# A change to a kernel

A Trainium2 kernel in Tile for eight cores. Each change is traced through the code before it is run; then its result is given, and at the end why.

## The inputs

From the reference program:

~~~python
D_MODEL = 1024
BATCH = 1
SEQ = 1024
DEPTH = 1
PLE_DIM = 256
D_FF = 2816
HG_HEADS = 8
HG_DK = 128
HG_DV = 128
HG_WIDTH = HG_HEADS * HG_DK
HG_VWIDTH = HG_HEADS * HG_DV
CHUNK = 64
POOL_WINDOWS = (2, 4, 8, 16)
POOL_GROUPS = 4
POOL_CH = 128
POOL_WIDTH = POOL_GROUPS * POOL_CH
IN_SIZES = (HG_WIDTH, HG_WIDTH, HG_VWIDTH, HG_VWIDTH, POOL_WIDTH, D_MODEL, D_MODEL)
IN_COLS = HG_WIDTH * 2 + HG_VWIDTH * 2 + POOL_WIDTH + 2 * D_MODEL
EPS = 1e-6
kernel_name = "hybrid_hgrn2_pool_macaron_block"
_drawn_inputs = setup_float32
def setup_float32(seed: int = 0) -> dict:
    key = jax.random.key(0)
    ks = jax.random.split(key, 26)
    L = DEPTH
    return {
        "x": jax.random.normal(ks[0], (BATCH, SEQ, D_MODEL), jnp.float32),
        "p": jax.random.normal(ks[1], (DEPTH, BATCH, SEQ, PLE_DIM), jnp.float32),
        "ffn1_norm": _gain(ks[2], (L, D_MODEL)),
        "ffn1_w1": _normal(ks[3], (L, D_MODEL, D_FF), D_MODEL),
        "ffn1_w3": _normal(ks[4], (L, D_MODEL, D_FF), D_MODEL),
        "ffn1_w2": _normal(ks[5], (L, D_FF, D_MODEL), D_FF),
        "mix_norm": _gain(ks[6], (L, D_MODEL)),
        "w_in": _normal(ks[7], (L, D_MODEL, IN_COLS), D_MODEL),
        "hgrn_lb": 0.1 * jax.random.normal(ks[8], (L + 1, HG_WIDTH), jnp.float32),
        "hgrn_onorm": _gain(ks[9], (L, HG_VWIDTH)),
        "w_branch_a": _normal(ks[10], (L, HG_VWIDTH, D_MODEL), HG_VWIDTH),
        "pool_w": _normal(ks[11], (L, POOL_GROUPS, POOL_CH, POOL_CH), POOL_CH),
        "pool_scale": _gain(ks[12], (L, POOL_WIDTH)),
        "w_branch_b": _normal(ks[13], (L, POOL_WIDTH, D_MODEL), POOL_WIDTH),
        "w_out": _normal(ks[14], (L, D_MODEL, D_MODEL), D_MODEL),
        "ffn2_norm": _gain(ks[15], (L, D_MODEL)),
        "ffn2_w1": _normal(ks[16], (L, D_MODEL, D_FF), D_MODEL),
        "ffn2_w3": _normal(ks[17], (L, D_MODEL, D_FF), D_MODEL),
        "ffn2_w2": _normal(ks[18], (L, D_FF, D_MODEL), D_FF),
        "ple_norm": _gain(ks[19], (L, D_MODEL)),
        "ple_w_gate": _normal(ks[20], (L, D_MODEL, D_MODEL), D_MODEL),
        "ple_w_proj": _normal(ks[21], (L, PLE_DIM, D_MODEL), PLE_DIM),
        "ple_post_norm": _gain(ks[22], (L, D_MODEL)),
        "final_norm": _gain(ks[23], (D_MODEL,)),
    }
def setup_float32(seed=0):
    import zlib
    import numpy as np
    out = dict(_drawn_inputs(seed))
    spreads = {}
    factors = {'ffn1_norm': 6.679,
     'mix_norm': 4.826,
     'hgrn_lb': 8.0,
     'hgrn_onorm': 99.517,
     'pool_scale': 79.926,
     'ffn2_norm': 27.494,
     'ple_norm': 200.0,
     'ple_post_norm': 200.0,
     'final_norm': 24.628}
    for name, (base, spread) in spreads.items():
        noise = np.random.default_rng([zlib.crc32(name.encode()), seed]).standard_normal(out[name].shape)
        drawn = base * np.exp(spread * noise) if base else spread * noise
        out[name] = __import__('jax').numpy.asarray(drawn.astype(out[name].dtype))
    for name, factor in factors.items():
        out[name] = (out[name] * factor).astype(out[name].dtype)
    return out
def setup_inputs():
    return {k: jnp.asarray(v).astype(jnp.bfloat16) for k, v in setup_float32(0).items()}
~~~

## The kernel

This version passes the check below. Parts that the changes do not touch are left out, as marked.

~~~python
import numpy as np
import ml_dtypes
import concourse.bass as bass
from concourse import mybir
from concourse.libnrt import PhysicalAddress
from concourse.replica_groups import get_dma_mask_from_physical, logical_to_physical_core_id
from concourse.kernels.custom_comms.operand import DstId, remote_transfer
BF = mybir.dt.bfloat16
F32 = mybir.dt.float32
ACT = mybir.ActivationFunctionType
OP = mybir.AluOpType
P = 128
EPS = 1e-6
GROUP = [list(range(8))]
NFF = 11
WINDOWS = (2, 4, 8, 16)
def input_shard_spec():
    ab = ("core_a", "core_b")
    return {
        "x": (None, ab, None),
        "p": (None, None, ("core_a", "core_b", "hbm"), None),
        "ffn1_w1": (None, None, "hbm"),
# ... lines 23 to 35 left out
NM = 8
def _shared_consts():
    s = np.arange(P)[:, None]
    t = np.arange(P)[None, :]
    parts = [np.eye(P), s <= t]
    for b in (64, 32, 16):
        ref = (t // (2 * b)) * 2 * b + b - 1
        parts.append(np.where(t > ref, (s > ref) & (s <= t), (s > t) & (s <= ref)))
    ref = (t // 16) * 16 + 7
    parts.append(1.0 * ((s > ref) & (s <= t)) - 1.0 * ((s > t) & (s <= ref)))
    parts.append(s > t)
    parts.append((s // 16 == t // 16) & (s <= t))
    return np.concatenate([np.asarray(a, np.float32) for a in parts], axis=1).astype(ml_dtypes.bfloat16)
NRANK = 6 * P + 3
# ... lines 50 to 66 left out
def kernel(tc, ins, outs):
    nc = tc.nc
    pe, act, dve, pool_e, sp = nc.tensor, nc.scalar, nc.vector, nc.gpsimd, nc.sync
    out = outs[0]
    cst_d = nc.inline_tensor(_shared_consts(), name="cst_tab")
    rk_d = nc.inline_tensor(_rank_consts(), name="rank_tab")
    ENG = mybir.EngineType
# ... lines 74 to 79 left out
    ):
        def K(name, shape, dt=BF, tag=None):
            return kp.tile(shape, dt, name=name, tag=tag or name)
        def lg(name, shape, dt=F32):
            return pb.tile(list(shape), dt, name=name, tag="lg")
        def sm(name, shape, dt=F32):
            return ps.tile(list(shape), dt, name=name, tag="sm")
        DEPTH = 3
        CLAMP = float(np.exp(80.0))
        def mm(o, l, r, start, stop):
            pe.matmul(o, lhsT=l, rhs=r, start=start, stop=stop)
# ... lines 91 to 93 left out
        xn = K("xn0", [P, 2, 1024], tag="xn")
        pool_e.dma_start(out=vec[:], in_=ins["ffn1_norm"][0].rearrange("(k c) -> k c", c=P))
        for c in range(2):
            for h in range(2):
# ... lines 98 to 105 left out
        SW = 4 * P + 4 + 32
# ... lines 107 to 110 left out
        def ld(out, in_):
            after, gate_on[0] = gate_on[0], None
            d = sp.dma_start(out=out, in_=in_)
            dep = lambda x: tc.add_manual_dep(d.ins, x.ins.name, mybir.DependencyInfo(
                mybir.DependencyClass.Sync, mybir.DependencyReason.DATA))
            if len(inflight) >= 6:
                dep(inflight[-(DEPTH if len(inflight) > 9 else 6)])
            if after is not None:
                dep(after)
            inflight.append(d)
        def bcast_row(dst, src):
            ld(dst, src.partition_broadcast(P).rearrange("q o c -> q (o c)"))
        lbr = K("lbr", [P, 2, 512], tag="qs")
        def small_loads():
            sp.dma_start(out=vec2[0:8, :], in_=ins["mix_norm"][0].rearrange("(k c) -> k c", c=P))
            sp.dma_start(out=vec2[8:16, :], in_=ins["ffn2_norm"][0].rearrange("(k c) -> k c", c=P))
            sp.dma_start(out=vec2[16:18, :], in_=ins["pool_scale"][0].rearrange("(k c) -> k c", c=P))
# ... lines 128 to 141 left out
        def load_down(n):
            a2 = ins["ffn%d_w2" % n][0]
            w2 = []
            for c in range(6):
                nk = 2 if c < 5 else 1
                t = K("w2_%d_%d" % (n, c), [P, nk, 1024], tag="w2_%d" % c)
                ld(t[:], a2[c * 256:c * 256 + nk * P, :].rearrange("(k p) c -> p k c", p=P))
                w2.append(t)
            return w2
# ... lines 151 to 159 left out
        def load_win(n, tags):
            w = 256 if n == "u" else 512
            cw = w // len(tags)
            ts = []
            for i, tag in enumerate(tags):
                t = K("win_%s%d" % (n, i), [P, 8, cw], tag=tag)
                step = 4 if cw == 512 else 8
                for kk in range(0, 8, step):
                    ld(t[:, kk:kk + step, :], wi[kk * P:(kk + step) * P, bass.ds(hb * w + (off[n] + i * cw), cw)].rearrange("(k p) c -> p k c", p=P))
                ts.append(t)
            return ts
        pool_e.memset(cst[:, 0, :], 0.0)
        pool_e.affine_select(out=cst[:, 0, :], in_=cst[:, 0, :], pattern=[[-1, P]], compare_op=OP.not_equal,
                             fill=1.0, base=0, channel_multiplier=1)
        onB = K("onB", [P, 512])
        win = {"f": load_win("f", ["win_f"])}
        ident = cst[:, 0, :]
        CP, CLEV, CD, CS, MSK = 1, slice(1, 5), 5, 6, 7
# ... lines 178 to 188 left out
        S = K("S", [P, 8, P])
# ... lines 190 to 194 left out
        dve.memset(S[:, 4:8], 0.0)
        onec, mhalf = st[:, 13:14], st[:, 14:15]
        act.activation(st[:, 12:13], onec, ACT.Copy)
        def vbc(r0, n, w):
            return vecT[:, r0:r0 + n].unsqueeze(2).to_broadcast([P, n, w])
        def hs_(h):
            return slice(h * P, (h + 1) * P)
# ... lines 202 to 206 left out
        with cc_cm as cc:
            sem_i = [0]
            def next_sem():
                sem_i[0] += 1
                return cc.sems[sem_i[0] - 1]
            def swap(*pairs):
                sems = [next_sem() for _ in pairs]
                for arm in tc.SwitchCoreId([ENG.Pool], n=128):
                    pa = PhysicalAddress.from_phys(arm.pa.phys ^ 1)
                    for sem, (dst, src) in zip(sems, pairs):
                        cc.remote_dma_fused([remote_transfer(
                            dst_ids=[DstId(rid=pa.rid, pnc=pa.pnc)], dma_engine_mask=0xFFFF,
                            remote_sem=sem.sem, src=src, dst=dst)])
                for sem, (dst, src) in zip(sems, pairs):
                    cc.wait_inc(sem, 16, acquire=[dst])
            def gather(dsts, srcs):
                sems = [[next_sem() for _ in range(2)] for _ in srcs]
                for arm in tc.SwitchCoreId([ENG.Pool], n=256):
                    rank, parity = arm.logical % 8, arm.pa.node_id % 2
                    base = arm.logical % 128 - rank
                    phys = [logical_to_physical_core_id(base + r, parity) for r in range(8)]
                    assert phys[rank] % 128 == arm.pa.phys % 128
                    masks = [get_dma_mask_from_physical(phys[r] % 128, phys[0] % 128) for r in range(8)]
                    for (near, far), dst, src in zip(sems, dsts, srcs):
                        if rank:
                            pa = PhysicalAddress.from_phys(phys[0])
                            cc.remote_dma_fused([remote_transfer(
                                dst_ids=[DstId(rid=pa.rid, pnc=pa.pnc)], dma_engine_mask=masks[rank],
                                remote_sem=(near if rank < 4 else far).sem, src=src, dst=dst[:, rank - 1, :])])
                        else:
                            cc.wait_inc(near, sum(m.bit_count() for m in masks[1:4]), acquire=[dst[:, 0:3, :]])
                            cc.wait_inc(far, sum(m.bit_count() for m in masks[4:]), acquire=[dst[:, 3:7, :]])
            def rpow(dst, mean):
                dve.tensor_scalar(dst, mean, EPS, None, OP.add)
                n = dst.shape[-1]
                pool_e.tensor_tensor(dst, dst, mhalf if n == 1 else mhalf.to_broadcast([P, n]), OP.pow)
            dgs = {}
            def r_diag(i, h):
                dg = wk.tile([P, 2, P], BF, name="dg", tag="dg")
                dve.tensor_scalar(dg[:, 0], ident, rcol[:, i, h:h + 1], None, OP.mult)
                dve.scalar_tensor_tensor(dg[:, 1], ident, rcol[:, i, h:h + 1], dg[:, 0], OP.mult, OP.subtract)
                dgs[h] = dg
            def r_bcast(h, rs):
                for n in range(2):
                    mm(rs[:, hs_(h)], onesf[:], dgs[h][:, n], n == 0, n == 1)
            def r_store(rs):
                act.activation(rbc[:, 0, :], rs[:, 0:256], ACT.Copy)
                act.activation(rbc[:, 1, :], rs[:, 0:256], ACT.Copy, scale=0.5)
# ... lines 255 to 258 left out
            def sq_x(h, c):
                sq = wk.tile([P, 512], BF, name="sqx", tag="sq3")
                act.activation(sq[:], xn[:, h, c * 512:(c + 1) * 512], ACT.Square, scale=1.0 / 32,
                               accum_out=st[:, h * 2 + c:h * 2 + c + 1])
# ... lines 263 to 287 left out
            def up_mm(w1, w3, m, pp, hs, which=(0, 1), ks=range(8), first=True, last=7):
                c = min(m // 2, 4)
                o = (m - 2 * c) * P
                for i in which:
                    w = (w1, w3)[i]
                    for k in ks:
                        mm(pp[:, i, hs], w[c][:, k, o:o + P], hT[:, k, hs], first and k == 0, k == last)
            pend = []
            def up_flush():
                while pend:
                    m, ab, sl, gT = pend.pop(0)
                    dve.tensor_tensor(gT[:, m, :], ab[:, 1, :], sl[:], OP.mult)
            def up_evac(m, pp, gT):
                ab = wk.tile([P, 2, 256], F32, name="ab", tag="ab")
                dve.tensor_tensor(ab[:], pp[:], rbc[:], OP.mult)
                sl = wk.tile([P, 256], F32, name="sl", tag="sl")
                act.activation(sl[:], ab[:, 0, :], ACT.Silu)
                up_flush()
                pend.append((m, ab, sl, gT))
            def new_pp():
                return sm("up", [P, 2, 256])
            ALL = slice(0, 256)
# ... lines 310 to 337 left out
            def send(acc, h, ch, snd, scale):
                cs = slice(ch * 4, ch * 4 + 4)
                sent[0] = act.activation(snd[:, h, cs, :], acc[:], ACT.Copy, scale=scale)
                if ch == 1:
                    swap(*[(r_x1[h * 2 + c][:], snd[:, h, c * 4:c * 4 + 4, :]) for c in range(2)])
            def keep(acc, h, ch, resid, xres, scale):
                cs = slice(ch * 4, ch * 4 + 4)
                if scale == 1.0:
                    dve.tensor_tensor(xres[:, h, cs, :], acc[:], resid[:, h, cs, :], OP.add)
                else:
                    dve.scalar_tensor_tensor(xres[:, h, cs, :], acc[:], scale, resid[:, h, cs, :], OP.mult, OP.add)
            sqs = {}
            sent = [None]
            def take(h, ch, xres, g0, add=True, n_act=0, square=True):
# ... lines 352 to 359 left out
                sq = wk.tile([P, 4, P], BF, name="nsq", tag="nsq")
# ... lines 361 to 363 left out
            def ss_mm(h, rs):
                for ch in range(2):
                    for d in range(4):
                        mm(rs[:, 256 + h:257 + h], sqs[h, ch][:, d, :], oneb[:], ch == 0 and d == 0, ch == 1 and d == 3)
            snd = K("snd1", [P, 2, 8, P], tag="xn")
            def down(h):
                def part(acc, ch, ms):
                    for d in range(4):
                        ds = slice((ch * 4 + d) * P, (ch * 4 + d + 1) * P)
                        for m in ms:
                            mm(acc[:, d, :], w2[m // 2][:, m % 2, ds], gT[:, m, hs_(h)], m == 0 and d == 0, m == NFF - 1 and d == 3)
# ... lines 375 to 410 left out
            def nat(w, h, n):
                t = sm("nat", [P, n])
                for k in range(8):
                    mm(t[:], hT[:, k, hs_(h)], w[:, k, :], k == 0, k == 7)
                return t
            rs = lg("rs", (P, 512))
            def r_col(i, h, rs):
                rpow(rcol[:, i, h:h + 1], rs[:, 256 + h:257 + h])
# ... lines 419 to 469 left out
            ES = K("ES", [P, 2, 512])
            kn = K("kn", [P, 2, 512])
            ke = K("ke", [P, 2, 512])
            E = K("E", [P, 8, 4, P], tag="win_f")
            Ep = K("Ep", [P, 2, 8, P], tag="w2_0")
            tot = K("tot", [P, 8], F32)
            UA = K("UA", [P, 4, P], F32, tag="UA")
            stt = K("stt", [P, SW])
            def sums():
                act.activation(kn[:], lf[:], ACT.Exp)
                dve.tensor_scalar(kn[:], kn[:], -1.0, 1.0, OP.mult, OP.add)
                for h in range(2):
                    sp_ = sm("sfx", [P, 512])
                    mm(sp_[:], cst[:, CS, :], lf[:, h], True, True)
                    act.activation(ES[:, h], sp_[:], ACT.Exp)
                    dve.tensor_tensor(ke[:, h], kn[:, h], ES[:, h], OP.mult)
                totp = sm("totp", [P, 8])
                for n in range(8):
                    mm(totp[:, n:n + 1], lf[:, n // 4, (n % 4) * P:(n % 4 + 1) * P], cst[:, CP, P - 1:P], True, True)
                act.activation(tot[:], totp[:], ACT.Exp)
# ... lines 490 to 493 left out
            def r05(n):
                return rbc[:, 1:2, :].to_broadcast([P, n, 256])
# ... lines 496 to 500 left out
            def dmat(h, e):
                dp = sm("dp", [P, 4, P])
                mm(dp[:], lf[:, h, e * P:(e + 1) * P], cst[:, CLEV, :], True, True)
                act.activation(E[:, h * 4 + e], dp[:], ACT.Exp)
            def ddiag(h):
                dp = sm("dp", [P, 4, P])
                for e in range(4):
                    mm(dp[:, e, :], lf[:, h, e * P:(e + 1) * P], cst[:, CD, :], True, True)
                for i, sgn in enumerate((1.0, -1.0)):
                    act.activation(Ep[:, i, h * 4:h * 4 + 4, :], dp[:], ACT.Exp, scale=sgn)
# ... lines 511 to 562 left out
            def og_mm(h, cols=range(2)):
                if h not in ogps:
                    ogps[h] = sm("ogp", [P, 512])
                for c in cols:
                    for k in range(8):
                        mm(ogps[h][:, c * 256:(c + 1) * 256], hT[:, k, hs_(h)], win["og"][c][:, k, :], k == 0, k == 7)
            def og_act(h):
                act.activation(tog[:, h], ogps[h][:], ACT.Tanh, scale=rh[:, h:h + 1])
                act.activation(sog[:, h], ogps[h][:], ACT.Copy, scale=rh[:, h:h + 1])
            def og_pool(h):
                pool_e.tensor_tensor(sog[:, h], sog[:, h], onB[:], OP.mult)
            def og_dve(h):
                dve.scalar_tensor_tensor(sog[:, h], tog[:, h], 1.0, sog[:, h], OP.add, OP.mult)
            hb_pool, hb_dve = [e_.partition_id() % 2 for e_ in (pool_e, dve)]
            pst_p, pst_d, pst_t = [
                r_st[:].rearrange("p (j h) c -> p h j c", h=2)[:, bass.ds(b_, 1)].rearrange("p o j c -> p (o j) c")
# ... lines 579 to 587 left out
            def state_coefs():
                pool_e.tensor_tensor(tmp[:], pst_p[:, 0:3, 512:516], actB[:, 0], OP.mult)
                pool_e.tensor_tensor(tmp[:], tmp[:], actB[:, 1], OP.add)
                pool_e.tensor_tensor(cf[:, 1, :], actB[:, 0, 1, :], tmp[:, 2, :], OP.mult)
                pool_e.tensor_tensor(cf[:, 0, :], actB[:, 0, 0, :], tmp[:, 2, :], OP.mult)
                pool_e.tensor_tensor(cf[:, 0, :], cf[:, 0, :], tmp[:, 1, :], OP.mult)
                pool_e.tensor_tensor(*bcl(1, pst_p))
            dmat(1, 1)
            og_mm(0, range(1))
# ... lines 597 to 604 left out
            KQ = [KQ01[:, 0], KQ01[:, 1], K("KQ2", [P, 8, P], tag="w2_5")[:]]
# ... lines 606 to 624 left out
            def gate_mul(t):
                for c in range(2):
                    dve.tensor_tensor(xga[:, c].rearrange("p (a b) -> p a b", a=2), t[c][:], r05(2), OP.mult)
            def gate_tanh(dst):
                for c in range(2):
                    act.activation(dst[:, c * 2:c * 2 + 2, :].rearrange("p a b -> p (a b)"), xga[:, c], ACT.Tanh)
# ... lines 631 to 665 left out
            for h in range(2):
                o_ps = lg("o_ps", (P, 4, P))
                ops.append(o_ps)
                for e in range(4):
# ... lines 670 to 672 left out
                    mm(o_ps[:, e, :], qt[:, h * 4 + e, :], (S0b if h == 0 else Sm)[:, e, :], False, True)
            pool_e.tensor_tensor(hl[:], pst_p[:, 0:3, 516:548], prev[:].unsqueeze(2).to_broadcast([P, 3, 32]), OP.mult)
            for jj in (1, 2):
                pool_e.tensor_tensor(hl[:, 0], hl[:, 0], hl[:, jj], OP.add)
            pool_e.tensor_tensor(pl[:, :, 0:16], pl[:, :, 0:16], hl[:, 0].rearrange("p (g t) -> p g t", g=2), OP.add)
            og_pool(1)
            for h in range(2):
                og_dve(h)
            def head_norm(h):
                for e in range(4):
                    sq = wk.tile([P, P], BF, name="osq", tag="osq")
                    act.activation(sq[:], ops[h][:, e, :], ACT.Square, scale=128.0 ** -0.5, accum_out=so[:, h, e:e + 1])
                rpow(so[:, h], so[:, h])
            otps = {}
            def head_out(h):
                for e in range(4):
                    dve.scalar_tensor_tensor(og[:, h, e, :], ops[h][:, e, :], so[:, h, e:e + 1], sog[:, h, e * P:(e + 1) * P], OP.mult, OP.mult)
            def head_send(h):
                otp = sm("otp", [P, 4, P], BF)
                for e in range(4):
                    pe.transpose(otp[:, e, :], og[:, h, e, :], ident)
                dve.tensor_copy(osnd[:, h], otp[:])
                swap((r_o[:, h], osnd[:, h]))
            def mix():
                mp = sm("mix", [P, 2, 256])
                for g in range(2):
                    mm(mp[:, g, :], pw[:, g, :], pl[:, g, :], True, True)
                for g in range(2):
                    sent[0] = act.activation(osm[:, g, :], mp[:, g, :], ACT.Copy, scale=vecT[:, 24 + g:25 + g])
                swap((r_m[:], osm[:]))
# ... lines 703 to 726 left out
            gate_mul(gbp)
            gate_tanh(sgb)
            t2 = K("t2", [P, 4, 256], F32, tag="w2_3")
            yb = [sm("yb", [P, 2, 256]) for _ in range(2)]
            for c in range(4):
                cs = hs_(c)
                for k in range(4):
                    mm(yb[c // 2][:, c % 2, :], wb[:, k, cs], osm[:, k, :] if k < 2 else r_m[:, k - 2, :], k == 0, k == 3)
            for c in range(4):
                dve.scalar_tensor_tensor(t2[:, c, :], sgb[:, c, :], 1.0, yb[c // 2][:, c % 2, :], OP.add, OP.mult)
            ya = [lg("ya", (P, 4, P)) for _ in range(2)]
            def ya_mm(h, src, k0, cs=range(4)):
                for c in cs:
                    for k in range(4):
                        mm(ya[h][:, c, :], wa[:, k0 + k, hs_(c)], src[:, h, k, :], (k0, c, k) == (0, 0, 0), (k0, c, k) == (4, 3, 3))
            def y_out(h):
                t1 = wk.tile([P, 4, P], F32, name="ty1", tag="ab")
                dve.scalar_tensor_tensor(t1[:], sga[:, :, hs_(h)], 1.0, ya[h][:], OP.add, OP.mult)
                dve.tensor_tensor(yT[:, :, hs_(h)], t1[:], t2[:, :, hs_(h)], OP.add)
            ya_mm(0, osnd, 0)
            ya_mm(1, osnd, 0, range(2))
            ya_mm(0, r_o, 4)
            y_out(0)
            ya_mm(1, osnd, 0, range(2, 4))
            ya_mm(1, r_o, 4)
            y_out(1)
            ep = []
            def ep_mm(n, ks):
                if n == len(ep):
                    ep.append(sm("ep", [P, 512]))
                for k in ks:
                    mm(ep[n][:], pT[:, k, :], wp[:, k, n * 512:(n + 1) * 512], k == 0, k == 1)
            def wout(h):
                accs = [sm("acc", [P, 4, P]) for _ in range(2)]
                def part(ch, ks):
                    for k in ks:
                        for d in range(4):
                            mm(accs[ch][:, d, :], wo[:, k, (ch * 4 + d) * P:(ch * 4 + d + 1) * P], yT[:, k, hs_(h)], k == 0 and d == 0, k == 3 and d == 3)
                for ch in range(2):
                    part(ch, range(4))
                    send(accs[ch], h, ch, snd2, 0.5)
                    if h == 0:
                        keep(accs[ch], 0, ch, x1, x2, 0.5)
                    else:
                        take(0, ch, x2, 16, n_act=1, square=False)
                        if ch == 1:
                            for c in range(2):
                                keep(accs[c], 1, c, x1, x2, 0.5)
            wout(0)
            wout(1)
            gate_on[0] = sent[0]
            for t, l in zip((w1n, w3n), load_up(2, (2, 3, 4))):
                t.extend(l)
            w2n = load_down(2)
            bcast_row(gpost[:], ins["ple_post_norm"][0:1, :])
            bcast_row(gple[:], ins["ple_norm"][0:1, :])
            bcast_row(gfin[:], ins["final_norm"].rearrange("(o c) -> o c", o=1))
            for ch in range(2):
                act.activation(sqs[0, ch][:], x2[:, 0, ch * 4:ch * 4 + 4, :], ACT.Square)
            ev = K("ev", [P, 1024], tag="kT")
            for n in range(2):
                ep_mm(n, range(2))
            ex = K("ex", [P, 1024], F32, tag="win_v")
            for n in range(2):
                act.activation(ex[:, n * 512:(n + 1) * 512], ep[n][:], ACT.Copy)
            x2b = K("x2b", [P, 2, 8, P], tag="xT")
            gT = K("gT2", [P, NFF, 256], tag="gT")
            NS = 4
            pps = [lg("up", (P, 2, 256)) if m == 2 else new_pp() for m in range(NS)]
            rs = lg("rs", (P, 512))
            for ch in range(2):
                take(1, ch, x2, 16, n_act=1)
            for h in range(2):
                for ks in (range(4), (5, 6, 7, 4)):
                    for m in range(3):
                        up_mm(w1n, w3n, m, pps[m], hs_(h), (0,), ks, last=4)
                for m in range(NS):
                    up_mm(w1n, w3n, m, pps[m], hs_(h), (1,) if m < 3 else (0, 1))
                    if m == 1:
                        ss_mm(h, rs)
                        r_col(2, h, rs)
                        r_diag(2, h)
            pps.append(new_pp())
            for h in range(2):
                r_bcast(h, rs)
            r_store(rs)
            up_mm(w1n, w3n, NS, pps[NS], ALL)
            for m in range(NS + 1):
                up_evac(m, pps[m], gT)
            for m in range(NS + 1, NFF):
                pp = new_pp()
                up_mm(w1n, w3n, m, pp, ALL)
                up_evac(m, pp, gT)
                if m == 5:
                    for n in range(2):
                        sq = wk.tile([P, 512], BF, name="sqe", tag="sq3")
                        act.activation(sq[:], ex[:, n * 512:(n + 1) * 512], ACT.Square, scale=1.0 / 32, accum_out=st[:, 9 + n:10 + n])
                if m == 6:
                    dve.tensor_tensor(st[:, 6:7], st[:, 9:10], st[:, 10:11], OP.add)
                    rpow(st[:, 8:9], st[:, 6:7])
                if m == 7:
                    dve.tensor_scalar(st[:, 8:9], st[:, 8:9], 0.5, None, OP.mult)
                if m in (8, 9):
                    act.activation(x2b[:, m - 8], x2[:, m - 8], ACT.Copy)
            up_flush()
            dve.scalar_tensor_tensor(ev[:], ex[:], st[:, 8:9], gpost[:], OP.mult, OP.mult)
            wg = []
            for i in range(4):
                t = K("wg%d" % i, [P, 8, 256], tag=("w1_0", "w3_0", "w1_1", "w3_1")[i])
                ld(t[:], ins["ple_w_gate"][0][:, i * 256:(i + 1) * 256].rearrange("(k p) c -> p k c", p=P))
                wg.append(t)
            w2 = w2n
            osd = K("osd", [P, 2, 512], tag="sga")
            x3 = K("x3", [P, 1024], F32, tag="win_q")
            h3 = K("h3", [P, 1024], tag="qs")
            h3T = K("h3T", [P, 8, P], tag="kn")
            s3 = K("s3", [P, 8], F32)
            def down2(c0, w, other):
                tok = bass.ds(P - phb * P if other else phb * P, P)
                dp = sm("dn", [P, w])
                for m in range(NFF):
                    mm(dp[:], gT[:, m, tok], w2[m // 2][:, m % 2, c0:c0 + w], m == 0, other and m == NFF - 1)
                if not other:
                    x2v = x2b[:].rearrange("p h d t -> p d h t")
                    hsel = bass.ds(phb, 1)
                    n = w // P
                    for i in range(n):
                        mm(dp[:, i * P:(i + 1) * P], x2v[:, c0 // P + i, hsel, :].rearrange("p o t -> p (o t)"), ident, False, i == n - 1)
                return dp
            for n in range(2):
                dp = down2(n * 512, 512, True)
                act.activation(osd[:, n, :], dp[:], ACT.Copy)
                swap((r_x3[n], osd[:, n, :]))
            cuts = (0, 256, 512, 768, 896, 1024)
            qr = [slice(a, b) for a, b in zip(cuts, cuts[1:])]
            gp = [lg("gp", (P, 256)) if i < 2 else sm("gp", [P, qr[i].stop - qr[i].start]) for i in range(5)]
            def gate(i, ks):
                for k in ks:
                    w = wg[min(i, 3)][:, k, :]
                    mm(gp[i][:], h3T[:, k, :], w if i < 3 else w[:, hs_(i - 3)], k == 0, k == 7)
            def x3_q(q, dp):
                qs_ = slice(q * 256, (q + 1) * 256)
                dve.tensor_tensor(x3[:, qs_], dp[:], r_x3[q // 2][:, (q % 2) * 256:(q % 2) * 256 + 256], OP.add)
                dve.tensor_tensor(h3[:, qs_], x3[:, qs_], gple[:, qs_], OP.mult)
                sq = wk.tile([P, 512], BF, name="sq3", tag="sq3")
                act.activation(sq[:, 0:256], x3[:, qs_], ACT.Square, scale=1.0 / 16, accum_out=s3[:, q:q + 1])
            def tr_q(q):
                h3p = sm("h3p", [P, 2, P], BF)
                for d in range(2):
                    pe.transpose(h3p[:, d, :], h3[:, (q * 2 + d) * P:(q * 2 + d + 1) * P], ident)
                dve.tensor_copy(h3T[:, q * 2:q * 2 + 2, :], h3p[:])
            def x3e(n):
                ns = slice(n * 512, (n + 1) * 512)
                dve.tensor_tensor(x3[:, ns], x3[:, ns], ev[:, ns], OP.add)
            x3_q(0, down2(0, 256, False))
            x3_q(1, down2(256, 256, False))
            tr_q(0)
            x3_q(2, down2(512, 256, False))
            tr_q(1)
            x3_q(3, down2(768, 256, False))
            tr_q(2)
            dve.scalar_tensor_tensor(s3[:, 4:5], s3[:, 0:1], 4 * EPS, s3[:, 1:2], OP.add, OP.add)
            gate(0, range(4))
            gate(1, range(4))
            dve.scalar_tensor_tensor(s3[:, 5:6], s3[:, 4:5], s3[:, 2:3], s3[:, 3:4], OP.add, OP.add)
            pool_e.tensor_tensor(s3[:, 5:6], s3[:, 5:6], mhalf, OP.pow)
            tr_q(3)
            for ks in (range(4, 6), range(6, 8)):
                for i in range(2):
                    gate(i, ks)
            for i in range(2, 5):
                gate(i, range(8))
            x3e(0)
            x3e(1)
            x4 = K("x4", [P, 1024], F32, tag="x1")
            th = K("th", [P, 1024], tag="xn")
            xg = K("xg", [P, 1024], tag="win_v")
            s4 = K("s4", [P, 8], F32)
            def th_q(i):
                act.activation(th[:, qr[i]], gp[i][:], ACT.Tanh, scale=s3[:, 5:6])
            def sq_q(n, ns):
                sq = wk.tile([P, 512], BF, name="sq4", tag="sq3")
                act.activation(sq[:, 0:ns.stop - ns.start], x4[:, ns], ACT.Square, scale=1.0 / 32, accum_out=s4[:, n:n + 1])
            def xg_h(eng, n):
                n2 = slice(n * 512, (n + 1) * 512)
                eng.tensor_tensor(xg[:, n2], x4[:, n2], gfin[:, n2], OP.mult)
            def mul(i):
                dve.tensor_tensor(th[:, qr[i]], th[:, qr[i]], ev[:, qr[i]], OP.mult)
            def add(i):
                dve.tensor_tensor(x4[:, qr[i]], x3[:, qr[i]], th[:, qr[i]], OP.add)
            for i in range(3):
                th_q(i)
            mul(0)
            mul(1)
            add(0)
            sq_q(0, qr[0])
            add(1)
            xg_h(pool_e, 0)
            th_q(3)
            th_q(4)
            mul(2)
            add(2)
            mul(3)
            mul(4)
            add(3)
            add(4)
            sq_q(1, qr[1])
            sq_q(2, slice(512, 896))
            sq = wk.tile([P, 512], BF, name="sq4", tag="sq3")
            dve.scalar_tensor_tensor(sq[:, 0:P], x4[:, qr[4]], 1.0 / 1024, x4[:, qr[4]], OP.mult, OP.mult, accum_out=s4[:, 3:4])
            dve.scalar_tensor_tensor(s4[:, 4:5], s4[:, 3:4], EPS, s4[:, 0:1], OP.add, OP.add)
            dve.scalar_tensor_tensor(s4[:, 5:6], s4[:, 4:5], s4[:, 1:2], s4[:, 2:3], OP.add, OP.add)
            pool_e.tensor_tensor(s4[:, 5:6], s4[:, 5:6], mhalf, OP.pow)
            xg_h(dve, 1)
            res = K("res", [P, 2, 512], tag="yT")
            for n in range(2):
                ns = slice(n * 512, (n + 1) * 512)
                dve.tensor_scalar(res[:, n], xg[:, ns], s4[:, 5:6], None, OP.mult)
            gather([every[:, 0], every[:, 1]], [res[:, 0], res[:, 1]])
        with tc.If(pid == 0):
            for n in range(2):
                o = out[0, :, n * 512:(n + 1) * 512]
                sp.dma_start(out=o[0:P, :], in_=res[:, n])
            for n in range(2):
                o = out[0, :, n * 512:(n + 1) * 512]
                for a, b in ((1, 4), (4, 8)):
                    sp.dma_start(out=o[a * P:b * P, :].rearrange("(r p) f -> p r f", p=P), in_=every[:, n, a - 1:b - 1, :])
~~~

## The check

Each version is built for the chip and then run in the instruction-level simulator with its race detector on. The run must end, and the outputs must be finite and agree with the reference within bounds. A version can fail by a data race, a semaphore race, a deadlock, NaN or inf, wrong values, a read of memory that it has not written, or a refusal by the build. The simulator fills memory that was never written with NaN and refuses most reads of bytes that still belong to an earlier tile. Tile gives a tile its slot at its first write; tiles of one tag take their slots in the order in which the code first writes them, while other ready work may be reordered; a deadlock over slots is found when the kernel is built.

## Change 1, to the kernel above

~~~diff
--- before.py
+++ after.py
@@ -924,24 +924,24 @@
             xg_h(pool_e, 0)
             th_q(3)
             th_q(4)
+            sq_q(1, qr[1])
             mul(2)
             add(2)
             mul(3)
             mul(4)
             add(3)
             add(4)
-            sq_q(1, qr[1])
+            dve.scalar_tensor_tensor(s4[:, 4:5], s4[:, 0:1], EPS, s4[:, 1:2], OP.add, OP.add)
             sq_q(2, slice(512, 896))
             sq = wk.tile([P, 512], BF, name="sq4", tag="sq3")
             dve.scalar_tensor_tensor(sq[:, 0:P], x4[:, qr[4]], 1.0 / 1024, x4[:, qr[4]], OP.mult, OP.mult, accum_out=s4[:, 3:4])
-            dve.scalar_tensor_tensor(s4[:, 4:5], s4[:, 3:4], EPS, s4[:, 0:1], OP.add, OP.add)
-            dve.scalar_tensor_tensor(s4[:, 5:6], s4[:, 4:5], s4[:, 1:2], s4[:, 2:3], OP.add, OP.add)
-            pool_e.tensor_tensor(s4[:, 5:6], s4[:, 5:6], mhalf, OP.pow)
+            dve.scalar_tensor_tensor(s4[:, 5:6], s4[:, 4:5], s4[:, 2:3], s4[:, 3:4], OP.add, OP.add)
+            pool_e.tensor_tensor(s4[:, 6:7], s4[:, 5:6], mhalf, OP.pow)
             xg_h(dve, 1)
             res = K("res", [P, 2, 512], tag="yT")
             for n in range(2):
                 ns = slice(n * 512, (n + 1) * 512)
-                dve.tensor_scalar(res[:, n], xg[:, ns], s4[:, 5:6], None, OP.mult)
+                dve.tensor_scalar(res[:, n], xg[:, ns], s4[:, 6:7], None, OP.mult)
             gather([every[:, 0], every[:, 1]], [res[:, 0], res[:, 1]])
         with tc.If(pid == 0):
             for n in range(2):
~~~

### Trace

1. The diff, in order.
 - `sq_q(1, qr[1])` moves up, from after `add(4)` to after `th_q(4)` and before `mul(2)`. It touches ScalarE, `x4[:, 256:512]`, a `sq` tile of tag "sq3" and `s4[:, 1:2]`.
 - A new DVE op before `sq_q(2, ...)` writes `s4[:, 4:5]` from `s4[:, 0:1]`, EPS and `s4[:, 1:2]`.
 - The old `s4[:, 4:5]` op, which read columns 3 and 0, is removed.
 - The `s4[:, 5:6]` op now reads columns 4, 2 and 3.
 - The Pool pow writes `s4[:, 6:7]` instead of working in place on `s4[:, 5:6]`.
 - The `res` scaling reads `s4[:, 6:7]`.

2. Does the moved `sq_q(1, qr[1])` read `x4[:, 256:512]` before it is written? `cuts` gives qr[0]=0:256, qr[1]=256:512, qr[2]=512:768, qr[3]=768:896, qr[4]=896:1024. The writer is `add(1)`: `dve.tensor_tensor(x4[:, qr[1]], x3[:, qr[1]], th[:, qr[1]], OP.add)`. It is traced right after `sq_q(0, qr[0])` and before `xg_h(pool_e, 0)`, so it still precedes the new place. Tile tracks the read after write across DVE and ScalarE and generates the semaphore. Closed by the `add(1)` line. The later `add(2)` to `add(4)` write 512:1024 and are not needed by this square.

3. Is the order of first writes under tag "sq3" changed? Before: sq_q(0), sq_q(1), sq_q(2), then the DVE `sq`. After: sq_q(0), sq_q(1), sq_q(2), then the DVE `sq`. The order is the same, all [P, 512] bf16. Each tile is written once by the op that also yields the accumulator, and nothing reads it later. sq_q(1) waits at most for an earlier sq3 tile's release, which depends on earlier squares only; those depend on pieces written earlier. The bufs number of `wk` is in the left-out lines, but no accessor of an earlier sq3 tile comes after a later one. No cycle arises.

4. The ScalarE neighbours: `th_q(3)`, `th_q(4)`, then Square for qr[1]. `th_q(3)` and `th_q(4)` write th 768:1024, which `mul(3)` and `mul(4)` read. Square waits on `add(1)`, which waits on `mul(1)` and `th_q(1)`, all earlier. Nothing earlier waits for sq_q(1). The Square follows Tanh as sq_q(0) did; a needed table load is placed by the compiler back end, as the Trainium skill's page on ScalarE activation LUTs states.

5. New op: `dve.scalar_tensor_tensor(s4[:, 4:5], s4[:, 0:1], EPS, s4[:, 1:2], OP.add, OP.add)` computes s4[0] + EPS + s4[1]. Who writes columns 0 and 1? `accum_out=s4[:, n:n + 1]` with n=0 and n=1, both traced before it. The result goes to column 4 of `[P, 8]` F32, an SBUF [P, 1] fp32 operand. Both tensor inputs start at partition 0, so the same quadrant. The form is that of the removed line.

6. Final sum: `s4[:, 5:6]` = s4[4] + s4[2] + s4[3], with `s4[:, 2:3]` passed as the pointer scalar, fp32. Column 2 comes from `sq_q(2, slice(512, 896))`, covering 512:896 with scale 1/32, squared 1/1024. Column 3 comes from the DVE op over qr[4]=896:1024 with 1.0/1024 and `accum_out=s4[:, 3:4]`. Column 0 covers 0:256 and column 1 covers 256:512. Total coverage is 256+256+384+128 = 1024. EPS enters once. Before: s3 + EPS + s0, + s1 + s2. After: s0 + EPS + s1, + s2 + s3. The sum is the same up to fp32 rounding.

7. Same-engine hazards: column 3 is written by an accumulator output on DVE and read by the very next DVE op. The Trainium skill's VectorE page warns that such a read is stale without a semaphore. In the old code too the `s4[:, 4:5]` op read column 3 directly after. Tile traces RAW dependencies per instruction and generates all semaphores, so the wait is present for operand `s4[:, 3:4]`. Column 4 is now written some DVE ops earlier, and the read is tracked likewise.

8. Pool pow: input `s4[:, 5:6]`, exponent `mhalf`, output `s4[:, 6:7]`. Column 6 exists, since the shape is 8 wide. Is column 6 read before this write? Only the `res` line `dve.tensor_scalar(res[:, n], xg[:, ns], s4[:, 6:7], None, OP.mult)` reads it, after pow. No other line reads `s4[:, 5:6]` expecting the root; `s3[:, 5:6]` in `th_q` is another tile. Separate output and input are legal on GPSIMD, all in SBUF.

9. Does the early DVE op stall in a cycle? It waits on ScalarE sq_q(1), which waits on DVE `add(1)`, earlier. `sq_q(2)` waits on `add(2)` and `add(3)`, both before it on DVE. No loop.

10. No suspicion stayed open. The riskiest new access is the `s4[:, 6:7]` read in the `res` scaling, closed by the pow line that now writes it; next is sq_q(1)'s early read, closed by `add(1)`. The forecast is that the version passes.

Verdict before the run: it passes the check (chance of passing: 96 in 100).

### Result

The version passed the check.

## Why change 1 passed

A near version read memory that it had not written, or went out of bounds:

~~~text
concourse.bass_interp.WorkerFailure: Worker process crashed during simulation: 3 (exit code 1), 5 (exit code 1), 6 (exit code 1)
Worker 3 raised RuntimeError: Attempt to read data for sbuf tensor s4_3781 (id: 224) accessed memory that's uninitialized
(The other workers' errors are in this exception's `raised`, and on stderr.)
~~~

From that version to this one:

~~~diff
--- before.py
+++ after.py
@@ -925,4 +925,5 @@
             th_q(3)
             th_q(4)
+            sq_q(1, qr[1])
             mul(2)
             add(2)
@@ -932,10 +933,9 @@
             add(4)
             dve.scalar_tensor_tensor(s4[:, 4:5], s4[:, 0:1], EPS, s4[:, 1:2], OP.add, OP.add)
-            sq_q(1, qr[1])
             sq_q(2, slice(512, 896))
             sq = wk.tile([P, 512], BF, name="sq4", tag="sq3")
             dve.scalar_tensor_tensor(sq[:, 0:P], x4[:, qr[4]], 1.0 / 1024, x4[:, qr[4]], OP.mult, OP.mult, accum_out=s4[:, 3:4])
             dve.scalar_tensor_tensor(s4[:, 5:6], s4[:, 4:5], s4[:, 2:3], s4[:, 3:4], OP.add, OP.add)
-            dve.tensor_tensor(s4[:, 6:7], s4[:, 5:6], mhalf, OP.pow)
+            pool_e.tensor_tensor(s4[:, 6:7], s4[:, 5:6], mhalf, OP.pow)
             xg_h(dve, 1)
             res = K("res", [P, 2, 512], tag="yT")
~~~

The change could break most easily at the new op `dve.scalar_tensor_tensor(s4[:, 4:5], s4[:, 0:1], EPS, s4[:, 1:2], OP.add, OP.add)`. It now reads column 1 before `sq_q(2, slice(512, 896))`, where the old code read column 1 only after all the squares. Column 1 has one writer, the `accum_out=s4[:, n:n + 1]` of `sq_q(1, qr[1])`. That call now stands after `th_q(4)`, ahead of the new op, so Tile sees a write and then a read and orders ScalarE before VectorE.

The near version had `sq_q(1, qr[1])` after that op. Tile takes dependencies in the order the code accesses a tile, so the read had no earlier writer to wait for. The message says `s4_3781` was read uninitialized and names no column. Column 1 is the only one that fits: at that op column 0 is written, and columns 2, 3, 4, 5 and 6 are each written before their own reads. The other difference, the power on `dve` instead of `pool_e`, leaves no column unwritten.

The early square has its input: `add(1)` writes `x4[:, 256:512]` before it. The sums still cover 256 + 256 + 384 + 128 = 1024 columns, with EPS added once. The deciding rule, a write before the read in code order, follows from the check and the message. Chip behaviour: not run.

The trace in hindsight. Step 5 decided it: it asked who writes columns 0 and 1 and found both accumulator writes "traced before it". Step 2 supports it by placing `add(1)` ahead of the moved square. Step 10 ranks the `s4[:, 6:7]` read as the riskiest new access, while the near version's run points to the column 1 read of step 5. The result settles step 3's doubt over the "sq3" slots, whose count stands in left-out lines: the build found no deadlock. The pass also agrees with step 6's sum and step 7's tracked dependencies in the simulator; the stale read that step 7 cites for VectorE is not tried on a chip here.

To carry over. When part of a sum of accumulator columns is moved earlier, check for each column it reads that the op with that `accum_out` stands before it in the code, and that this op's own input is written by then.
